# A change to a kernel

A Trainium2 kernel in raw Bass. Each change is traced through the code before it is run; then its result is given, and at the end why.

## The inputs

From the reference program:

~~~python
D_MODEL = 1024
BATCH = 1
SEQ = 512
DEPTH = 1
DEC_BATCH = 1
DEC_SEQ = 32
PAST_LEN = 256
CHUNK = 64
SSM_EXPAND = 2
D_INNER = SSM_EXPAND * D_MODEL
SSM_HEAD_DIM = 64
SSM_HEADS = D_INNER // SSM_HEAD_DIM
SSM_GROUPS = 8
SSM_HPG = SSM_HEADS // SSM_GROUPS
D_STATE = 128
SSM_CONV = 4
CONV_DIM = D_INNER + 2 * SSM_GROUPS * D_STATE
HEAD_DIM = 64
N_HEADS = D_MODEL // HEAD_DIM
N_KV_HEADS = 4
Q_PER_KV = N_HEADS // N_KV_HEADS
WINDOW = 128
PREV_CHUNKS = WINDOW // CHUNK
ROT_DIM = HEAD_DIM // 4
ROPE_THETA = 500000.0
D_FF = ((8 * D_MODEL // 3 + 255) // 256) * 256
FFN_CONV = 3
NORM_EPS = 1e-6
_IN_WIDTHS = (D_INNER, CONV_DIM, SSM_HEADS, N_HEADS * HEAD_DIM, N_KV_HEADS * HEAD_DIM, N_KV_HEADS * HEAD_DIM, 2 * D_MODEL)
IN_SPLITS = tuple(sum(_IN_WIDTHS[:i + 1]) for i in range(len(_IN_WIDTHS) - 1))
IN_WIDTH = sum(_IN_WIDTHS)
kernel_name = 'hybrid_ssd_swa_sink_convffn_stream_step'
~~~

The reference program's inputs, by name, type and shape:

~~~text
x_prompt: float32 [1, 512, 1024]
x_sample: float32 [1, 32, 1024]
cache_k: float32 [1, 1, 128, 4, 64]
cache_v: float32 [1, 1, 128, 4, 64]
state_ssm: float32 [1, 1, 32, 64, 128]
state_conv: float32 [1, 1, 3, 4096]
state_ffn_conv: float32 [1, 1, 2, 2816]
c_prompt: float32 [1, 1024]
c_sample: float32 [1, 1024]
w_ada: float32 [1, 1024, 6144]
b_ada: float32 [1, 6144]
norm_mix_pre: float32 [1, 1024]
norm_mix_post: float32 [1, 1024]
w_in: float32 [1, 1024, 9760]
ssm_conv_w: float32 [1, 4, 4096]
ssm_conv_b: float32 [1, 4096]
ssm_dt_bias: float32 [1, 32]
ssm_a_log: float32 [1, 32]
ssm_d: float32 [1, 32]
ssm_norm: float32 [1, 2048]
attn_sinks: float32 [1, 16]
w_ssm_out: float32 [1, 2048, 1024]
w_att_out: float32 [1, 1024, 1024]
w_out: float32 [1, 1024, 1024]
norm_ffn_pre: float32 [1, 1024]
norm_ffn_post: float32 [1, 1024]
w_ffn_in: float32 [1, 1024, 5632]
ffn_conv_w: float32 [1, 3, 2816]
ffn_conv_b: float32 [1, 2816]
w_ffn_out: float32 [1, 2816, 1024]
~~~

## The kernel

This version passes the check below. Parts that the changes do not touch are left out, as marked.

~~~python
from contextlib import ExitStack
import concourse.bass as bass
import numpy as np
from concourse import mybir
F32 = mybir.dt.float32
F32R = mybir.dt.float32r
ALU = mybir.AluOpType
ACT = mybir.ActivationFunctionType
AX = mybir.AxisListType
P = 128
D = 1024
KB = D // P
T, S = 512, 32
GAP = 4
S0 = T + GAP
TW = S0 + S
# ... lines 17 to 20 left out
KV, CH, WIN = 4, 64, 128
KEYS = WIN + CH
FT = 22
ATT_CHUNKS = T // CH
# ... lines 25 to 27 left out
SCAN = [(128 * c, 128) for c in range(T // 128)] + [(S0, S)]
# ... lines 29 to 35 left out
RANGES = [(0, T, 0), (S0, S, 1)]
# ... lines 37 to 42 left out
def build_layer(nc, i, o, scratch):
    top = ExitStack()
    def sb(stack, name, shape, dt=F32, side=None):
        return stack.enter_context(nc.sbuf_tensor(name, shape, dt, side=side))
    def sems(stack, names):
        return [stack.enter_context(nc.semaphore(n)) for n in names.split()]
    with top:
        psum = top.enter_context(nc.psum_tensor("psum", [P, 8, 512], F32))
        ident = sb(top, "ident", [P, P])
        ones = sb(top, "ones", [P, P])
        consts = sb(top, "consts", [P, 2])
        eps_c, one_c = consts[:, 0:1], consts[:, 1:2]
        vecs = sb(top, "vecs", [P, 4, KB])
        mod = sb(top, "mod", [P, 48, 2])
        gain = sb(top, "gain", [P, 2, KB, 2])
        gate = sb(top, "gate", [P, 2, KB, 2])
        c_silu = sb(top, "c_silu", [P, KB, CW])
        pick_rows = sb(top, "pick_rows", [P, 2])
        b_ada = sb(top, "b_ada", [P, 48])
        raw_w = [sb(top, f"raw_w{n}", [P, D]) for n in range(RAW_SLOTS)]
        w_hi = [sb(top, f"w_hi{n}", [P, KB, P], F32R) for n in range(HL_SLOTS)]
        w_lo = [sb(top, f"w_lo{n}", [P, KB, P], F32R) for n in range(HL_SLOTS)]
        hp_hi = sb(top, "hp_hi", [P, KB, TW], F32R)
        hp_lo = sb(top, "hp_lo", [P, KB, TW], F32R)
        def slot(s):
            return psum[:, 2 * s:2 * s + 2, 0:HW]
        class Stream:
            def __init__(self, stack, tag, sources, base, ready, following):
                self.own, self.src, self.base = len(sources), sources + following, base
                self.raw_ready, self.hl_ready = (RAW_SLOTS, HL_AHEAD) if ready else (0, 0)
                self.landed = sems(stack, " ".join(f"{tag}_landed{n}" for n in range(RAW_SLOTS)))
                self.hi_done, self.lo_done, self.used = sems(stack, f"{tag}_hi {tag}_lo {tag}_used")
# ... lines 75 to 94 left out
            def split_hi(self, act, n):
                if not self.splits(n):
                    return
                if n >= self.raw_ready:
                    act.wait_ge(self.landed[self.raw_slot(n)], 16 * self.landings(n))
                if n in self.wait_free:
                    sem, count = self.wait_free[n]
                    if count:
                        act.wait_ge(sem, count)
                elif n >= HL_SLOTS:
                    act.wait_ge(self.used, n - HL_SLOTS + 1)
                act.activation(flat(w_hi[self.hl_slot(n)]), raw_w[self.raw_slot(n)][:], ACT.Copy).then_inc(self.hi_done, 1)
# ... lines 107 to 117 left out
            def multiply(self, pe, out, hi, lo, first, last, done=None):
# ... lines 119 to 129 left out
                elif done is not None:
                    mm.then_inc(done, 1)
            def half(self, pe, out, n, k, hi, lo, h, done=None):
                if k == 0:
                    self.wait_split(pe, n)
                wh, wl = w_hi[self.hl_slot(n)][:, k, :], w_lo[self.hl_slot(n)][:, k, :]
                for j, (w, x) in enumerate(((wh, hi), (wh, lo), (wl, hi))):
                    mm = pe.matmul(out, w, x[:, k, h * HW:(h + 1) * HW], start=k == 0 and j == 0, stop=k == KB - 1 and j == 2)
                if k == KB - 1 and done is not None:
                    mm.then_inc(done, 1)
        def chain(sem):
            count = [0]
            def link(eng, ins):
                count[0] += 1
                ins.then_inc(sem, 1)
                eng.wait_ge(sem, count[0])
            return link
        def modulation_step(pe, bank, block, k):
            q = k % QUADS
            return pe.matmul(psum[CW * q:CW * (q + 1), bank, :], c_silu[:, k, :], block[:, k, :], start=k < QUADS,
                             stop=k >= KB - QUADS)
        def turn_rows(pe, bank, col, row):
            for b in range(ADA_W // P):
                mm = pe.matmul(psum[:, bank, col + 2 * b:col + 2 * b + 2], row[:, b * P:(b + 1) * P], pick_rows[:], start=True,
                               stop=True)
            return mm
# ... lines 156 to 161 stand in the diff
            return i["w_grp"][bass.ds(n * P, P), :]
        NK, NQ = 2, 8
        QK = NK + NQ
        DT, V0, G0 = QK, QK + 1, QK + 3
        NCH = G0 + GT
        w = Stream(top, "b", [i["w_qkv"][n] for n in range(G0)] + [group_chunk(n) for n in range(GT)],
                   0, False, [group_chunk(GT + n) for n in range(RAW_SLOTS)])
        with ExitStack() as st:
            CHUNK = KB // 2
            UP = [(SCALE1, 16), (SHIFT1, 0), (SCALE1 + 1, 24), (SHIFT1 + 1, 8)]
            MOD_BANK = [2, 3, 7, 7]
            FIRST = 2
            ada = [sb(st, f"ada{n}", [P, KB, ADA_W]) for n in range(len(UP))]
            mod_row = sb(st, "mod_row", [P, len(UP), ADA_W])
            x = sb(st, "x", [P, KB, TW])
            c_in = sb(st, "c_in", [P, KB, 2])
            c_th = sb(st, "c_th", [P, KB, 2])
            sq = [sb(st, f"sq{n}", [P, TW]) for n in range(2)]
            rstd = sb(st, "rstd", [P, TW])
            h = [sb(st, f"h{n}", [P, TW]) for n in range(2)]
            xr = [sb(st, f"xr{n}", [P, TW]) for n in range(2)]
            w_hi += [sb(st, f"wa_hi{n}", [P, KB, P], F32R) for n in range(FIRST)]
            w_lo += [sb(st, f"wa_lo{n}", [P, KB, P], F32R) for n in range(FIRST)]
            for n in range(FIRST):
                w.plan[n] = HL_SLOTS + n
                w.wait_free[FIRST + n] = (None, 0)
            (in_x0, in_x1, in_c, c_s, ada_done, row_s, turn_s, sq_s, root_s, dve_s, h_s, hi_s, sq_used, const_s,
             lo_s, add_s, pad_s, recip_s, xr_s, gain_s) = sems(
                st, "a_x0 a_x1 a_c a_silu a_ada_done a_row a_turn a_sq a_root a_dve a_h a_hi a_squsd a_const a_lo a_add a_pad"
                    " a_recip a_xr a_gain")
            in_ada = sems(st, " ".join(f"a_ada{n}" for n in range(2 * len(UP))))
# ... lines 193 to 195 left out
            with nc.Block(no_gpsimd_drain=True) as block:
# ... lines 197 to 216 left out
                def _(pool):
                    pool.memset(c_silu[:, :, 2:CW], 0.0).then_inc(pad_s, 1)
                    pool.memset(ones[:], 1.0).then_inc(const_s, 1)
                    pool.memset(h[0][:, T:S0], 0.0).then_inc(const_s, 1)
                    pool.memset(h[1][:, T:S0], 0.0).then_inc(const_s, 1)
                @block.scalar
                def _(act):
# ... lines 224 to 236 left out
                    w.split_hi(act, 0)
                    take_row(0)
                    w.split_hi(act, 1)
                    take_row(1)
                    act.wait_ge(const_s, 3)
                    for t in range(KB):
# ... lines 243 to 246 left out
                        for (a, b, s) in ((0, T, 0), (S0, TW, 1)):
# ... lines 248 to 255 left out
                        if t in (CHUNK + 1, CHUNK + 3):
                            w.split_hi(act, 2 + (t - CHUNK - 1) // 2)
# ... lines 258 to 340 left out
        with ExitStack() as loop_st:
# ... lines 342 to 345 left out
            att = ExitStack()
            loop_st.enter_context(att)
            kw = sb(att, "kw", [P, KV, KEYS])
            vw0 = sb(att, "vw0", [P, 256])
            vw1 = sb(att, "vw1", [CH, 256])
            sink = sb(att, "sink", [P, 2 * KV])
            sc = sb(att, "sc", [P, 2 * KV, KEYS])
            mx = sb(att, "mx", [P, 2 * KV])
            nmx = sb(att, "nmx", [P, 2 * KV])
            sm = sb(att, "sm", [P, 2 * KV])
            es = sb(att, "es", [P, 2 * KV])
            rden = sb(att, "rden", [P, 2 * KV])
            pt0 = [sb(att, f"pt0{n}", [P, 2, P]) for n in range(KV)]
            pt1 = [sb(att, f"pt1{n}", [CH, 2, P]) for n in range(KV)]
            oc = sb(att, "oc", [P, KB, CH])
            q_loop = sb(att, "q_loop", [P, KB, CH])
# ... lines 362 to 367 left out
            def load_keys(sp, sem, g):
                keys = scratch["k"][:, :, g * CH:g * CH + KEYS]
                for dst, src in ((q_loop[:], scratch["q"][g]), (kw[0:64, :, 0:KEYS], keys), (kw[64:128, :, 0:KEYS], keys)):
                    sp.dma_start(dst, src).then_inc(sem, 16)
            def load_values(sp, sem, g):
                sp.dma_start(vw0[:], scratch["v"][g * CH:g * CH + WIN, :]).then_inc(sem, 16)
                sp.dma_start(vw1[:], scratch["v"][g * CH + WIN:g * CH + WIN + CH, :]).then_inc(sem, 16)
            class Values:
# ... lines 376 to 383 left out
                def turn(self, pe, kv):
                    n, m, bank = self.n, 2 * self.n, self.bank + kv % 2
                    pe.wait_ge(self.pn_s, 2 * KV * self.turn_no + 2 * kv + 2)
                    if kv >= 2:
                        pe.wait_ge(self.pe_s, KV * self.turn_no + kv - 1)
                    for par in range(2):
                        pe.transpose(psum[:, bank, par * P:par * P + m], sc[0:m, 2 * kv + par, 0:WIN], ident[0:m, 0:m])
                        mm = pe.transpose(psum[0:n, bank, 256 + par * P:256 + par * P + m], sc[0:m, 2 * kv + par, WIN:WIN + n],
                                          ident[0:m, 0:m])
                    mm.then_inc(self.pt_s, 1)
                def values(self, pe):
                    n, m = self.n, 2 * self.n
                    pe.wait_ge(self.pe_s, KV * (self.turn_no + 1))
                    for kv in range(KV):
                        for par in range(2):
                            pe.matmul(psum[64 * par:64 * par + 64, 7, kv * m:kv * m + m], vw0[:, 64 * kv:64 * kv + 64],
                                      pt0[kv][:, par, 0:m], start=kv == 0, stop=False, skip_group_check=True)
                    for kv in range(KV):
                        for par in range(2):
                            mm = pe.matmul(psum[64 * par:64 * par + 64, 7, kv * m:kv * m + m], vw1[0:n, 64 * kv:64 * kv + 64],
                                           pt1[kv][0:n, par, 0:m], start=False, stop=True, skip_group_check=True)
                    mm.then_inc(self.pv_s, 1)
                def evac_out(self, act):
                    n, r = self.n, self.turn_no
# ... lines 408 to 413 stand in the diff
                    sp.dma_start(dst, oc[:, :, 0:self.n]).then_inc(self.out_s, 16)
            class SampleAttention(Values):
                def __init__(self, stack, tag, rows, q):
                    self.n, self.q, self.turn_no, self.bank = rows, q, 0, 4
                    self.all = sems(stack, " ".join(f"{tag}_{x}" for x in (
                        "keys_in scores scores_read maxima exps normed turned turned_read values out_read stored order").split()))
                    (self.in_s, self.s_s, self.se_s, self.nm_s, self.ex_s, self.pn_s, self.pt_s, self.pe_s, self.pv_s,
                     self.oc_s, self.out_s, self.dv_s) = self.all
                def scores(self, pe, kv):
                    n, m = self.n, 2 * self.n
                    if kv == 0:
                        pe.wait_ge(self.in_s, ATT_IN)
                    if kv >= 2:
                        pe.wait_ge(self.se_s, kv - 1)
                    for par in range(2):
                        rows = slice(64 * par, 64 * par + 64)
                        mm = pe.matmul(psum[0:m, 4 + 2 * (kv % 2) + par, 0:WIN + n], self.q[rows, 2 * kv:2 * kv + 2, :].rearrange("p a b -> p (a b)"),
                                       kw[rows, kv, 0:WIN + n], start=True, stop=True)
                    mm.then_inc(self.s_s, 1)
                def evac_scores(self, dve, kv):
                    n, m = self.n, 2 * self.n
                    dve.wait_ge(self.s_s, kv + 1)
                    dve.tensor_scalar(sc[0:m, 2 * kv:2 * kv + 2, 0:WIN + n], psum[0:m, 4 + 2 * (kv % 2):6 + 2 * (kv % 2), 0:WIN + n],
                                      HD ** -0.5, None, ALU.mult).then_inc(self.se_s, 1)
# ... lines 438 to 463 left out
            class PromptAttention(Values):
                def __init__(self, stack, tag, q):
                    self.n, self.q, self.turn_no, self.bank = CH, q, 0, 6
                    self.all = sems(stack, " ".join(f"{tag}_{x}" for x in (
                        "keys_in values_in scores maxima exps normed turned turned_read values out_read stored order zeroed sinks_in").split()))
                    (self.in_s, self.vin_s, self.s_s, self.nm_s, self.ex_s, self.pn_s, self.pt_s, self.pe_s, self.pv_s,
                     self.oc_s, self.out_s, self.dv_s, self.zero_s, self.sink_s) = self.all
                def first_key(self):
                    return max(WIN - CH * self.turn_no, 0)
                def scores(self, pe, kv):
# ... lines 474 to 476 left out
                    if kv == 0 and r >= 1:
                        pe.wait_ge(self.oc_s, r)
# ... lines 479 to 519 left out
            with ExitStack() as st:
# ... lines 521 to 540 left out
                AT = G0 + 2
                (in_s, init_s, evac_s, rot_s, rope_s, out_s0, out_s1, copy_s, acs_s, tr_s, dtp_s, sc_s,
                 dve_s, e_s) = sems(
                    st, "b_in b_init b_evac b_rot b_rope b_out0 b_out1 b_copy b_acs b_tr b_dtp b_sc b_dve b_e")
                ada_in = sems(st, "b_ada_in0 b_ada_in1")
                acs_out, tok_s = sems(st, "b_acs_out b_tok")
                at = SampleAttention(st, "s", S, sb(st, "q_sample", [P, KB, S]))
                vt_s, v_s, row_done, row_s, turn_s, bias_s = sems(st, "b_vt b_v b_rowdone b_row b_turn b_bias")
                out_s = [out_s0, out_s1]
                def q_dst(t):
                    return scratch["q"][0:ATT_CHUNKS, :, t, :].rearrange("c p k -> p c k")
                with nc.Block(no_gpsimd_drain=True) as block:
                    @block.sync
                    def _(sp):
# ... lines 555 to 558 left out
                        sp.dma_start(scratch["k"][:, 0:2, 0:WIN], zeros[0:64, :].rearrange("p (a b) -> p a b", a=2)).then_inc(copy_s, 16)
                        sp.dma_start(scratch["k"][:, 2:4, 0:WIN], zeros[0:64, :].rearrange("p (a b) -> p a b", a=2)).then_inc(copy_s, 16)
                        sp.dma_start(scratch["v"][0:WIN, :], zeros[:]).then_inc(copy_s, 16)
                        sp.dma_start(scratch["k"][:, :, WIN + T:], zeros[0:64, 0:KV * CH].rearrange("p (a b) -> p a b", a=KV)).then_inc(copy_s, 16)
                        sp.dma_start(scratch["v"][WIN + T:, :], zeros[0:CH, :]).then_inc(copy_s, 16)
                        for t in range(0, KB, 4):
                            sp.dma_start(scratch["q"][ATT_CHUNKS, :, t:t + 4, :], zeros[:].rearrange("p (a b) -> p a b", a=4)).then_inc(copy_s, 16)
                        sp.dma_start(scratch["att"][:, :, T:S0], zeros[:, 0:KB * GAP].rearrange("p (a b) -> p a b", a=KB)).then_inc(copy_s, 16)
                        sp.dma_start(scratch["ks"][:, :, 0:WIN], i["cache_k"]).then_inc(copy_s, 16)
                        sp.dma_start(scratch["vs"][0:WIN, :], i["cache_v"]).then_inc(copy_s, 16)
                        for j in range(NK):
                            for a in range(2):
                                kv = 2 * j + a
                                sp.dma_start(o["k_s"][64 * kv:64 * kv + 64, 0:WIN - S], i["cache_k"][:, kv, S:WIN]).then_inc(copy_s, 16)
                        sp.dma_start(o["v_s"][0:WIN - S, :], i["cache_v"][S:WIN, :]).then_inc(copy_s, 16)
# ... lines 574 to 577 left out
                        for n in range(RAW_SLOTS + HL_SLOTS, NCH):
# ... lines 579 to 587 left out
                            if j < QK:
                                sp.wait_ge(rope_s, j + 1)
                                r = qk_rot[j % 2]
                                if j < NK:
                                    for a in range(2):
                                        rows, kv = slice(64 * a, 64 * a + 64), 2 * j + a
                                        sp.dma_start(scratch["k"][:, kv, WIN:WIN + T], r[rows, 0:T]).then_inc(out_s[j % 2], 16)
                                        sp.dma_start(scratch["ks"][:, kv, WIN:WIN + S], r[rows, S0:TW]).then_inc(out_s[j % 2], 16)
                                    sp.dma_start(o["k_p"][P * j:P * j + P, :], r[:, T - WIN:T]).then_inc(out_s[j % 2], 16)
                                    sp.dma_start(o["k_s"][P * j:P * j + P, WIN - S:WIN], r[:, S0:TW]).then_inc(out_s[j % 2], 16)
                                else:
                                    t = j - NK
                                    sp.dma_start(q_dst(t), r[:, 0:T].rearrange("p (c k) -> p c k", k=CH)).then_inc(out_s[j % 2], 16)
                                    sp.dma_start(scratch["qs"][:, t, :], r[:, S0:TW]).then_inc(out_s[j % 2], 16)
                        sp.wait_ge(v_s, 2)
                        sp.dma_start(scratch["v"][WIN:WIN + T, :].rearrange("(a p) d -> p a d", p=P), v_sb[:, 0:4, :]).then_inc(copy_s, 16)
                        sp.dma_start(scratch["vs"][WIN:WIN + S, :], v_sb[0:S, 4, :]).then_inc(copy_s, 16)
                        sp.dma_start(o["v_p"], v_sb[:, 3, :]).then_inc(copy_s, 16)
                        sp.dma_start(o["v_s"][WIN - S:WIN, :], v_sb[0:S, 4, :]).then_inc(copy_s, 16)
                        sp.wait_ge(acs_s, 1)
                        sp.dma_start(scratch["acs"], acs[:]).then_inc(acs_out, 16)
                        for s in out_s:
                            sp.wait_ge(s, 96 + 32 * (NQ // 2))
                        sp.wait_ge(copy_s, 16 * (n_copy + 4))
                        load_attention(sp, at.in_s, S, at.q, scratch["qs"], scratch["ks"], scratch["vs"][0:WIN, :], scratch["vs"][WIN:WIN + S, :])
                        sp.dma_start(sink[:], i["sinks_s"]).then_inc(at.in_s, 16)
                        for n in range(NCH, NCH + RAW_SLOTS):
                            w.load(sp, n)
# ... lines 616 to 623 stand in the diff
                        pool.memset(raw[:, :, 0:LEAD], 0.0).then_inc(init_s, 1)
                        pool.memset(acs[:], 0.0).then_inc(init_s, 1)
                        pool.memset(edt[:], 0.0).then_inc(init_s, 1)
                        pool.memset(tok_all[:], 0.0).then_inc(init_s, 1)
                        for n in range(2 * HL_SLOTS, NCH + HL_AHEAD):
                            w.split_lo(pool, n)
                        w.all_split(pool)
                    @block.scalar
                    def _(act):
                        def take_rows(p):
                            for j in range(2):
                                act.wait_ge(row_done, 2 * p + j + 1)
                                act.activation(late_row[:, 2 - 2 * p + j, :], psum[:, 4 + j, :], ACT.Copy).then_inc(row_s, 1)
                        for n in range(NCH):
                            if n >= HL_SLOTS:
                                w.split_hi(act, n + 2)
                            if n == AT + 3:
                                at.evac_out(act)
                            act.wait_ge(w.used, n + 1)
                            if n < QK:
                                if n >= 2:
                                    act.wait_ge(rope_s, n - 1)
                                act.activation(halves(qk[n % 2][:]), slot(n % 2), ACT.Copy).then_inc(evac_s, 1)
                            elif n == DT:
# ... lines 648 to 655 left out
                            elif n < G0:
# ... lines 657 to 660 left out
                            else:
# ... lines 662 to 668 left out
                                if n == AT - 1:
                                    take_rows(1)
                                if n == AT + 1:
# ... lines 672 to 674 left out
                                if n == AT + 2:
# ... lines 676 to 678 left out
                    def _(dve):
# ... lines 680 to 682 left out
                        for n in range(QK):
                            dve.wait_ge(evac_s, n + 1)
                            if n >= 2:
                                dve.wait_ge(out_s[n % 2], 96 + 32 * ((n - 2) // 2))
# ... lines 687 to 701 left out
                        for j in range(2):
                            dve.wait_ge(vt_s, j + 1)
                            dve.tensor_copy(v_sb[:, 0:4, j * P:(j + 1) * P], psum[:, 4 + j, :].rearrange("p (a c) -> p a c", a=4))
                            dve.tensor_copy(v_sb[0:S, 4, j * P:(j + 1) * P], psum[0:S, 6 + j, 0:P]).then_inc(v_s, 1)
# ... lines 706 to 720 left out
                    def _(pe):
                        for n in range(NCH):
                            if n >= 2:
                                pe.wait_ge(evac_s, n - 1)
                            for k in range(KB):
# ... lines 726 to 729 left out
                                    pe.wait_ge(evac_s, n)
                                    pe.wait_ge(rope_s, QK)
                                    pe.wait_ge(row_s, 2)
                                    for a, (c0, L) in enumerate(SCAN):
                                        out = psum[0:L, 4 + j, a * P:a * P + P] if a < 4 else psum[0:L, 6 + j, 0:P]
                                        mm = pe.transpose(out, qk[(n - 1) % 2][:, c0:c0 + L], ident[:])
                                    mm.then_inc(vt_s, 1)
                                if n == DT + 1 and k == 2:
                                    pe.wait_ge(rope_s, QK - 1)
                                    pe.wait_ge(ada_in[0], 64)
                                    for j in range(2):
                                        for kk in range(KB):
                                            mm = modulation_step(pe, 4 + j, ada_g1[j], kk)
                                        mm.then_inc(row_done, 1)
                                if n == AT - 1 and k == 4:
                                    pe.wait_ge(v_s, 2)
                                    pe.wait_ge(ada_in[1], 64)
                                    for j in range(2):
                                        for kk in range(KB):
                                            mm = modulation_step(pe, 4 + j, ada_g1[j], kk)
                                        mm.then_inc(row_done, 1)
                                if n == AT + 1 and k == 1:
                                    pe.wait_ge(tok_s, 1)
                                    pe.wait_ge(bias_s, 1)
# ... lines 754 to 760 stand in the diff
                                    at.values(pe)
                            for j in {HL_SLOTS: range(HL_SLOTS)}.get(n, range(n - 1, n)):
                                if not HL_SLOTS <= n <= QK:
                                    break
                                if j == 0:
                                    pe.wait_ge(in_s, 96)
                                pe.wait_ge(evac_s, j + 1)
                                if j >= 2:
                                    pe.wait_ge(rope_s, j - 1)
                                for hh in range(2):
                                    mm = pe.matmul(psum[:, 4 + 2 * (j % 2) + hh, 0:HW], rot[:], qk[j % 2][:, hh * HW:(hh + 1) * HW],
                                                   start=True, stop=True)
                                mm.then_inc(rot_s, 1)
                            if n == AT:
                                pe.wait_ge(sc_s, 6)
                                pe.wait_ge(rope_s, QK)
                                for ci, (c0, L) in enumerate(SCAN):
                                    for a, src in enumerate((dt, edt, nacs)):
                                        mm = pe.transpose(psum[0:L, 7, 96 * ci + 32 * a:96 * ci + 32 * a + 32],
                                                          src[:, c0:c0 + L], ident[0:32, 0:32])
                                mm.then_inc(tr_s, 1)
                                for j in (2, 3, 0, 1):
                                    if j < 2:
# ... lines 784 to 789 left out
            with ExitStack() as st:
# ... lines 791 to 807 left out
                (conv_s, tap_s, th_s, silu_s, eb_s, cdec_s, tr_s, xd_s, bt_s, w_s, xt_s, dif_s, dece_s, y_s, ds_s,
                 ye_s, hst_s, evac_s, yout_s, gout_s, acsb_s, dve_s, h0_s, cbe_s, cout_s, ctx_s, last_in) = sems(st, names)
# ... lines 810 to 817 left out
                def load_decay(sp, g):
                    sp.dma_start(acs_b[:], scratch["acs"][g * HPG:(g + 1) * HPG, :].unsqueeze(0)
# ... lines 820 to 823 left out
                def store_y(sp, g):
                    sp.wait_ge(yout_s, g + 1)
                    sp.dma_start(scratch["y"][g * P:(g + 1) * P, :], y[:].rearrange("p a b -> p (a b)")).then_inc(gout_s, 16)
                def sync_group(sp, g):
# ... lines 828 to 843 left out
                    at.store(sp, scratch["att"][:, :, g * CH:(g + 1) * CH])
# ... lines 845 to 882 left out
                def act_group(act, g):
                    at.turn_no = g
                    def tap(t):
                        act.wait_ge(ctx_s, g + 1)
                        if g >= 1:
# ... lines 888 to 890 left out
                            elif t >= 2:
# ... lines 892 to 925 left out
                    w.split_hi(act, GT * g + 2)
# ... lines 927 to 930 left out
                    w.split_hi(act, GT * g + 3)
# ... lines 932 to 945 left out
                    w.split_hi(act, GT * g + 4)
# ... lines 947 to 950 left out
                    w.split_hi(act, GT * g + 5)
# ... lines 952 to 957 left out
                    w.split_hi(act, GT * g + 6)
# ... lines 959 to 966 left out
                    w.split_hi(act, GT * g + 7)
# ... lines 968 to 993 left out
                def dve_group(dve, g, link):
# ... lines 995 to 1049 left out
                    dve.tensor_copy(raw[:, 0:4, LEAD + S0 - 3:LEAD + S0],
# ... lines 1051 to 1228 left out
                with nc.Block(no_gpsimd_drain=True) as block:
                    @block.sync
                    def _(sp):
# ... lines 1232 to 1246 left out
                        sp.wait_ge(at.out_s, 16 * GROUPS)
# ... lines 1248 to 1255 left out
                    def _(act):
                        w.split_hi(act, 1)
# ... lines 1258 to 1262 left out
                    def _(dve):
                        link = chain(dve_s)
                        dve.memset(y[:, :, T:S0], 0.0)
# ... lines 1266 to 1273 left out
            att.close()
# ... lines 1275 to 1277 left out
        with ExitStack() as st:
            G1, A0 = 0, 4
            N1 = A0 + KB
# ... lines 1281 to 1295 left out
            free_s, = sems(st, "o_free")
# ... lines 1297 to 1312 left out
            with ExitStack() as ms:
# ... lines 1314 to 1326 left out
                (in_c, yn_s, yhi_s, ylo_s, th_s, m_s, dve_s, ahi_s, alo_s, alo_pool, ev_s, sq_s, add_s, ss_s, root_s, rec_s,
                 mhi_s, mlo_s) = sems(
                    ms, "m_c m_yn m_yhi m_ylo m_th m_m m_dve m_ahi m_alo m_alop m_ev m_sq m_add m_ss m_root m_rec m_mhi m_mlo")
                in_att = sems(ms, " ".join(f"m_att{n}" for n in range(6)))
                in_y = sems(ms, " ".join(f"m_y{n}" for n in range(Y_SLOTS)))
# ... lines 1332 to 1338 left out
                with nc.Block(no_gpsimd_drain=True) as block:
                    @block.sync
                    def _(sp):
                        def load_y(g):
                            sp.dma_start(flat(yl[g % Y_SLOTS]), scratch["y"][g * P:(g + 1) * P, :]).then_inc(in_y[g % Y_SLOTS], 16)
                        def load_att(t):
                            if t >= 6:
                                wait_att_lo(sp, max(n for n in range(t) if AL_BUF[n] == AL_BUF[t]))
                            sp.dma_start(al[t], scratch["att"][:, t, :]).then_inc(in_att[AL_BUF[t]], 16)
# ... lines 1348 to 1370 left out
                    def _(pool):
# ... lines 1372 to 1379 left out
                        for n in range(A0):
# ... lines 1381 to 1383 left out
                        w.split_lo(pool, A0)
                        att_lo(6)
                        w.split_lo(pool, A0 + 1)
# ... lines 1387 to 1389 left out
                        for m in range(2, GROUPS):
                            w.split_lo(pool, A0 + m)
                            y_lo(m)
                        for n in range(A0 + GROUPS, O0 + HL_SLOTS):
                            w.split_lo(pool, n)
                    @block.scalar
                    def _(act):
# ... lines 1397 to 1421 left out
                        w.split_hi(act, 1)
                        att_hi(0)
                        square(0)
                        act.wait_ge(w.used, G1 + 1)
                        act.activation(halves(mrg[:, KB - 1, :]), slot(0), ACT.Tanh, scale=0.5).then_inc(ev_s, 1)
                        w.split_hi(act, 2)
                        att_hi(1)
                        y_root(0)
                        square(1)
                        att_hi(2)
                        att_hi(3)
                        w.split_hi(act, 3)
                        att_hi(4)
                        att_hi(5)
                        y_root(1)
                        gate_tanh(0, 1, slot(1))
                        w.split_hi(act, A0)
                        gate_tanh(1, 2, slot(0))
                        att_hi(6)
                        y_hi(0)
                        square(2)
                        w.split_hi(act, A0 + 1)
                        att_hi(7)
                        gate_tanh(2, 3, slot(1))
                        y_root(2)
                        y_hi(1)
                        square(3)
                        for m in range(GROUPS):
                            if m + 3 < GROUPS:
                                y_root(m + 3)
                            w.split_hi(act, A0 + m + 2)
                            if m + 2 < GROUPS:
                                y_hi(m + 2)
                            if m + 4 < GROUPS:
                                square(m + 4)
                        def merged_hi(t):
                            act.wait_ge(m_s, KB + t + 1)
                            act.activation(hp_hi[:, t, :], mrg[:, t, :], ACT.Copy, scale=0.5).then_inc(mhi_s, 1)
                        for n in range(20):
                            if n in (17, 18, 19):
                                for t in range(2 * (n - 17), 2 * (n - 16)):
                                    merged_hi(t)
                            w.split_hi(act, N1 + n + 2)
                            if n % 3 == 2 and n < 15:
                                gate_tanh(n // 3 + AHEAD, N1 + n, slot(2))
                        merged_hi(6)
                        w.split_hi(act, O0 + 1)
                        merged_hi(7)
                    @block.vector
                    def _(dve):
                        link = chain(dve_s)
                        def add_squares(g):
                            dve.wait_ge(sq_s, g + 1)
                            if g >= 2:
                                dve.wait_ge(ss_s, g - 1)
                            dve.tensor_tensor(sq_sum[g % 2][:], sq[:, 0, :], sq[:, 1, :], ALU.add).then_inc(add_s, 1)
                        def gated(m):
                            if m == KB - 1:
                                dve.wait_ge(ev_s, 1)
                            dve.wait_ge(w.used, A0 + m + 1)
# ... lines 1482 to 1517 left out
                        for m in range(KB):
# ... lines 1519 to 1521 left out
                            elif m == KB - 1:
# ... lines 1523 to 1526 left out
                            link(dve, dve.scalar_tensor_tensor(out=halves(tmp[0][:]), in0=halves(ths[m % AHEAD]), scalar=1.0, in1=slot(m % 2),
                                                               op0=ALU.add, op1=ALU.mult))
                            dve.tensor_tensor(mrg[:, m, :], mrg[:, m, :], tmp[0][:], ALU.add).then_inc(m_s, 1)
                            dve.wait_ge(m_s, 8 + m + 1)
                        merged_lo(KB - 1)
                        dve.wait_ge(mlo_s, KB)
                    @block.tensor
                    def _(pe):
                        def tile(s, hi, lo, sums=None, at=None):
                            for k in range(KB):
                                w.multiply(pe, slot(s), hi[:, k, :], lo[:, k, :], k == 0, k == KB - 1)
                                if k == at:
                                    sum_squares(sums)
                        def sum_squares(g):
                            pe.wait_ge(add_s, g + 1)
                            if g >= 2:
                                pe.wait_ge(yn_s, 2 * (g - 1))
                            for hh in range(2):
                                mm = pe.matmul(sum_slot(g)[:, hh, :], ones[:], sq_sum[g % 2][:, hh * HW:(hh + 1) * HW],
                                               start=True, stop=True)
                            mm.then_inc(ss_s, 1)
                        tile(0, hp_hi, hp_lo)
                        tile(1, hp_hi, hp_lo, 0, 2)
                        pe.wait_ge(ev_s, 1)
# ... lines 1551 to 1557 stand in the diff
                            else:
                                pe.wait_ge(m_s, m - 1)
                            for k in range(KB):
                                if m == 0:
                                    wait_att_lo(pe, k)
                                w.multiply(pe, att_slot(m), hq_hi[:, k, :], hq_lo[:, k, :], k == 0, k == KB - 1)
                                if (m, k) in SUMS:
                                    sum_squares(SUMS[m, k])
                        for m in range(KB):
                            if m == 0:
                                pe.wait_ge(m_s, KB)
                            elif m >= 2:
                                pe.wait_ge(m_s, KB + m - 1)
                            for k in range(16):
                                if m == 0:
                                    pe.wait_ge(ylo_s, k + 1)
                                w.multiply(pe, slot(m % 2), wide_hi[:, k, :], wide_lo[:, k, :], k == 0, k == 15)
                            if m + AHEAD < KB:
                                if m == 0:
                                    pe.wait_ge(yn_s, 2 * GROUPS)
                                else:
                                    pe.wait_ge(th_s, m + AHEAD)
                                tile(2, hp_hi, hp_lo)
                        pe.wait_ge(m_s, 2 * KB - 1)
# ... lines 1582 to 1589 left out
            with ExitStack() as ms:
# ... lines 1591 to 1602 left out
                HALF_RANGES = [[(0, HW, 0)], [(HW, T - HW, 0), (S0, S, 1)]]
# ... lines 1604 to 1609 left out
                (add_s, ev_s, sqo_s, oss_s, sqx_s, ssx_s, root_s, x_s, h_s, hhi_s, dve_s, hlo_s) = sems(
                    ms, "o_add o_ev o_sqo o_oss o_sqx o_ssx o_root o_x o_h o_hhi o_dve o_hlo")
                x_in = sems(ms, " ".join(f"o_xin{n}" for n in range(4)))
                in_ada = sems(ms, " ".join(f"o_ada{n}" for n in range(4)))
                row_done, row_s, turn_s = sems(ms, "o_rowdone o_row o_turn")
                ROW_BANK = (5, 7, 1, 3)
                with nc.Block(no_gpsimd_drain=True) as block:
# ... lines 1617 to 1674 left out
                    def _(act):
# ... lines 1676 to 1709 left out
                        w.split_hi(act, O0 + 2)
                        out_tile(0, 0)
                        out_tile(0, 1)
                        w.split_hi(act, O0 + 3)
                        out_tile(1, 0)
                        out_tile(1, 1)
                        for m in range(2, KB):
                            w.split_hi(act, O0 + m + 2)
# ... lines 1718 to 1722 left out
                        w.split_hi(act, F0 + 2)
# ... lines 1724 to 1728 left out
                        w.split_hi(act, F0 + 3)
# ... lines 1730 to 1742 left out
                        w.split_hi(act, F0 + 4)
# ... lines 1744 to 1748 left out
                        w.split_hi(act, F0 + 5)
# ... lines 1750 to 1828 left out
                    def _(pe):
# ... lines 1830 to 1834 left out
                        def x_squares(c):
                            h, t = divmod(c, KB)
                            pe.wait_ge(sqx_s, c + 1)
                            sums(X_BANK[h], sqx[c % 4], t == 0, t == KB - 1).then_inc(ssx_s, 1)
# ... lines 1839 to 1856 left out
                        for m in range(2, KB):
                            pe.wait_ge(ev_s, evicted(1, m - 2))
                            for k in range(KB):
                                w.half(pe, psum[:, 2 * (m % 2) + 1, 0:HW], O0 + m, k, hp_hi, hp_lo, 1, free_s)
                                if (m, k) == (2, 3):
                                    out_squares(0)
                                elif (m, k) == (4, 3):
                                    x_squares(2)
                                elif (m, k) == (5, 3):
                                    x_squares(7)
                            if m < 4:
                                row_steps(m)
                            if m == 3:
                                x_squares(0)
                                x_squares(1)
                            elif m == 4:
                                pe.wait_ge(ev_s, evicted(0, KB - 1))
                                for a in range(2):
                                    pe.wait_ge(row_s, a + 1)
                                    mm = turn_rows(pe, 0, 8 * a, mod_row[:, a, :])
                                mm.then_inc(turn_s, 1)
                                for c in range(3, 7):
                                    x_squares(c)
                        def ffn_bank(n):
                            f, up = divmod(n, 2)
                            return 2 * (2 * up + f % 2)
                        for n in range(4):
                            for k in range(KB):
# ... lines 1885 to 1898 stand in the diff
                                row_steps(6)
                                row_steps(7)
                        pe.wait_ge(row_s, 4)
                        for k in range(KB):
                            pe.wait_ge(hlo_s, KB + k + 1)
                            for n in range(3):
                                w.half(pe, psum[:, ffn_bank(n) + 1, 0:HW], F0 + n, k, hq_hi, hq_lo, 1, w.used)
                        for k in range(KB):
                            w.half(pe, psum[:, ffn_bank(3) + 1, 0:HW], F0 + 3, k, hq_hi, hq_lo, 1, w.used)
                        w.block = (F0 + 4) * KB
            tile_s, = sems(st, "z_tile")
            wide_hi = sb(st, "wide_hi", [P, FT - KB, TW], F32R)
            wide_lo = sb(st, "wide_lo", [P, FT - KB, TW], F32R)
            with ExitStack() as ms:
                fpar = sb(ms, "fpar", [P, FT, 6])
                fr = [sb(ms, f"fr{n}", [P, LEAD + TW]) for n in range(2)]
                fst = sb(ms, "fst", [P, FT, 4])
                cvf = [tmp[1], tmp[2]]
                (in_s, fe_s, fcv_s, fth_s, fsl_s, ff_s, fhi_s, flo_s, fst_s, dve_s, z_s, o_s) = sems(
                    ms, "f_in f_e f_cv f_th f_sl f_f f_fhi f_flo f_st f_dve f_z f_o")
                sl = [sb(ms, f"fs{n}", [P, TW]) for n in range(2)]
                def split_ahead(split, eng, n):
                    if n < 2:
                        split(eng, F0 + 6 + n)
                    elif n >= 5:
# ... lines 1924 to 1926 left out
                with nc.Block(no_gpsimd_drain=True) as block:
# ... lines 1928 to 1947 left out
                    def _(act):
# ... lines 1949 to 1952 left out
                        for n in range(2 * FT):
                            split_ahead(w.split_hi, act, n)
# ... lines 1955 to 1970 left out
                    def _(dve):
# ... lines 1972 to 1977 left out
                        for f in range(FT):
                            dve.wait_ge(fe_s, f + 1)
                            r, c = fr[f % 2], cvf[f % 2]
                            link(dve, dve.tensor_copy(r[:, LEAD + S0 - 2:LEAD + S0], fpar[:, f, 4:6]))
# ... lines 1982 to 2014 left out
            with ExitStack() as ms:
                sq = [sb(ms, f"zsq{n}", [P, TW]) for n in range(2)]
                rs0 = sb(ms, "zrs", [P, TW])
                ev_s, sq_s, ss_s, root_s, y_s, dve_s, o_s = sems(ms, "z_ev z_sq z_ss z_root z_y z_dve z_o")
                fo = sb(ms, "fo", [P, KB, TW])
                sq_sum = sb(ms, "zsum", [P, TW])
                (add_s, gated_s, rec_s, part_s, sq7_s, fo7_s, turn_s, scaled_s, y_pool) = sems(
# ... lines 2022 to 2024 left out
                with nc.Block(no_gpsimd_drain=True) as block:
# ... lines 2026 to 2047 left out
                    def _(act):
                        n = 3
                        for m in range(LAST):
                            while n < FT and (n - 3 + 1) * KB <= (m + 1) * FT:
                                w.split_hi(act, Z0 + n)
# ... lines 2053 to 2063 left out
                        for p, (c0, L, bank, sbank) in enumerate(PARTS):
                            act.wait_ge(part_s, p + 1)
                            act.activation(sq[1][:, c0:c0 + L], psum[:, bank, 0:L], ACT.Square).then_inc(sq7_s, 1)
                            for g, (a, b) in enumerate(((c0, min(c0 + L, S0)), (S0, c0 + L))):
# ... lines 2068 to 2144 left out
def kernel(**inputs):
# ... lines 2146 to 2151 left out
    x[:, :, S0:] = a["x_sample"][0].T.reshape(KB, P, S).transpose(1, 0, 2)
# ... lines 2153 to 2155 left out
    at = np.cumsum([0, inner, conv_dim, n_heads, 1024, 256, 256, 2048])
# ... lines 2157 to 2183 left out
    pos[S0:] = 256 + np.arange(S)
# ... lines 2185 to 2193 left out
    sinks = np.repeat(sk.transpose(1, 0, 2).reshape(2, 2 * KV), CH, axis=0)
    sinks_s = np.concatenate([np.repeat(sk.transpose(1, 0, 2).reshape(2, 2 * KV), S, axis=0)] * 2, axis=0)
# ... lines 2196 to 2213 left out
    inner_dram = dict(q=(ATT_CHUNKS + 1, P, KB, CH), qs=(P, KB, S), k=(64, KV, WIN + T + CH), ks=(64, KV, WIN + S), v=(WIN + T + CH, 256),
                      vs=(WIN + S, 256), acs=(32, TW), att=(P, KB, TW), y=(GROUPS * P, 2 * TW))
# ... lines 2216 to 2219 left out
    scratch = {n: nc.dram_tensor(f"mem_{n}", s, F32, kind="Internal").ap() for n, s in inner_dram.items()}
    build_layer(nc, i, o, scratch)
# ... lines 2222 to 2236 left out
    return (rows(slice(0, T)), rows(slice(S0, TW)), state_out(got["ssm_p"]), conv_out(got["conv_p"]), kv_out(got["k_p"].T),
            kv_out(got["v_p"]), ffn_out(got["ffn"][:, :, 0:2]), state_out(got["ssm_s"]), conv_out(got["conv_s"]),
            kv_out(got["k_s"].T), kv_out(got["v_s"]), ffn_out(got["ffn"][:, :, 2:4]))
~~~

## The check

Each version is built for the chip and then run in the instruction-level simulator with its race detector on. The run must end, and the outputs must be finite and agree with the reference within bounds. A version can fail by a data race, a semaphore race, a deadlock, NaN or inf, wrong values, a read of memory that it has not written, or a refusal by the build. The simulator fills memory that was never written with NaN and refuses most reads of bytes that still belong to an earlier tile. The race detector takes semaphore waits and drains, with what follows from them, as order. Queue order serves between TensorE's matmuls and transposes, except in the row-tile case below; on another engine it does not order a compute instruction's write after an earlier compute instruction's read, whatever the distance. It also counts as data races, when nothing orders them, two engines on one PSUM bank and 32-partition quadrant, reads included; two matmuls from different row tiles of one tiling mode into one bank and quadrant; and two Pool instructions in which different Q7 cores both read or both write the same 16 partitions, the cores being counted from each operand's start partition. A wait on an engine's compute instruction covers its earlier compute instructions. Most reads of SBUF or PSUM bytes last written under another tensor's name are refused, padding included.

## Change 1, to the kernel above

~~~diff
--- before.py
+++ after.py
@@ -156,6 +156,7 @@
         def add_bias(dve, first, count, bank, col=0):
             return dve.tensor_tensor(mod[:, first:first + count, :], psum[:, bank, col:col + 2 * count].rearrange("p (a b) -> p a b", b=2),
                                      bcast_mid(b_ada[:, first:first + count], 2), ALU.add)
+        sample_out, = sems(top, "sample_out")
         late_st = ExitStack()
         late_row = sb(late_st, "late_row", [P, 4, ADA_W], side="right")
         def group_chunk(n):
@@ -408,6 +409,8 @@
                     act.wait_ge(self.pv_s, r + 1)
                     if r >= 1:
                         act.wait_ge(self.out_s, 16 * r)
+                    elif n == CH:
+                        act.wait_ge(sample_out, 16)
                     act.activation(oc[:, :, 0:n], psum[:, 7, 0:8 * n].rearrange("p (a b) -> p a b", a=8), ACT.Copy).then_inc(self.oc_s, 1)
                 def store(self, sp, dst):
                     sp.wait_ge(self.oc_s, self.turn_no + 1)
@@ -616,8 +619,8 @@
                         w.all_landed(sp)
                         sp.wait_ge(ada_in[1], 64)
                         sp.wait_ge(acs_out, 16)
-                        at.store(sp, scratch["att"][:, :, S0:TW])
-                        sp.wait_ge(at.out_s, 16)
+                        sp.wait_ge(at.oc_s, 1)
+                        sp.dma_start(scratch["att"][:, :, S0:TW], oc[:, :, 0:S]).then_inc(sample_out, 16)
                     @block.gpsimd
                     def _(pool):
                         pool.memset(zeros[:], 0.0).then_inc(init_s, 1)
@@ -754,7 +757,7 @@
                                 if n == AT + 1 and k in (1, 3):
                                     for kv in (k - 1, k):
                                         at.scores(pe, kv)
-                                u = (n - AT - 2) * KB + k - 5
+                                u = (n - AT - 2) * KB + k - 7
                                 if u in (0, 1, 3, 5):
                                     at.turn(pe, (u + 1) // 2)
                                 elif u == 7:
@@ -1551,7 +1554,7 @@
                         tile(0, hp_hi, hp_lo, 1, 4)
                         pe.wait_ge(th_s, 1)
                         tile(1, hp_hi, hp_lo)
-                        SUMS = {(0, 0): 2, (0, 7): 3, (1, 7): 4, (3, 0): 5, (4, 1): 6, (5, 2): 7}
+                        SUMS = {(0, 0): 2, (1, 3): 3, (2, 4): 4, (3, 5): 5, (4, 6): 6, (6, 0): 7}
                         for m in range(KB):
                             if m < 2:
                                 pe.wait_ge(th_s, m + 2)
@@ -1885,14 +1888,15 @@
                                 if n == 0:
                                     pe.wait_ge(hlo_s, k + 1)
                                 w.half(pe, psum[:, ffn_bank(n), 0:HW], F0 + n, k, hq_hi, hq_lo, 0)
-                                if n == 0 and k == 4:
+                                if (n, k) == (1, 5):
                                     out_squares(1)
+                                elif (n, k) == (2, 5):
+                                    x_squares(8)
+                                    x_squares(9)
                             if n == 1:
                                 pe.wait_ge(ev_s, len(OUT))
                                 row_steps(4)
                                 row_steps(5)
-                                x_squares(8)
-                                x_squares(9)
                             elif n == 2:
                                 for c in range(10, 16):
                                     x_squares(c)
~~~

### Trace

1. The hunks in order.
 - Hunk 1: new semaphore `sample_out` on the `top` stack.
 - Hunk 2: `evac_out` gains `elif n == CH: act.wait_ge(sample_out, 16)` before the write of `oc`.
 - Hunk 3: the sample store on sync becomes a wait on `at.oc_s`, then a DMA from `oc[:, :, 0:S]` to `scratch["att"][:, :, S0:TW]` with `sample_out` += 16. The wait on `at.out_s` at the block's end goes.
 - Hunk 4: the sample turns and values shift by two k steps (`k - 5` to `k - 7`); banks 4, 5 and 7.
 - Hunk 5: `SUMS` moves the sums of squares 3 to 7 to later (m, k); `ss_s`, `add_s`, `yn_s`.
 - Hunk 6: `out_squares(1)` moves from (0, 4) to (1, 5), and `x_squares(8)`, `x_squares(9)` from the end of n = 1 to (2, 5).

2. Hunks 1 to 3: can the prompt's first `evac_out` overwrite `oc` while the sample store still reads it? For the sample, `self.n` = S = 32, so neither branch waits, and `oc` has no earlier reader there. For the prompt, n = CH = 64 and `turn_no` = 0, so the `elif` holds and ScalarE waits for 16. Only one DMA increments `sample_out`, by 16, and the Trainium skill's DMA page states that the full 16 means that all data landed. At r = 1 the wait is `self.out_s` >= 16, and the r = 0 store sits behind the evacuation that waited. `oc` belongs to `att`, which closes only after the loop block, so its bytes stay owned. The increment of `oc_s` comes from the evacuation itself, so the DMA reads finished bytes. This closes.

3. Who orders the sample store before `load_att` reads `scratch["att"][:, t, :]`, columns S0 to TW included? ScalarE passes `sample_out` >= 16, then increments the prompt's `oc_s`. The sync engine stores behind that, and waits `at.out_s` for `16 * GROUPS` before the block ends. The chain is complete. The prompt stores write columns `g * CH` onward, below S0 = 516 for the eight groups of 64, so they are disjoint.

4. Hunk 4: do all turns and the values still run? The splits `GT * g + 2` to `GT * g + 7` in `act_group`, six per group, give GT = 6. Then NCH = G0 + 6, and the last n is G0 + 5 = AT + 3. At n = AT + 2, k = 7, u = 0. At n = AT + 3, u = 8 + k - 7 = k + 1, so u = 1, 3, 5, 7 at k = 0, 2, 4, 6. All four turns and `at.values` run. ScalarE's `at.evac_out` at n = AT + 3 waits `pv_s` >= 1. Does PE need ScalarE beyond that point to get there? PE at n = AT + 3 waits `evac_s` >= AT + 2, and that wait needs chunks up to AT + 1 only, and the split of AT + 3 was issued by ScalarE at iteration AT + 1. The softmax, and the reads of turned scores, stand partly in lines left out; nothing printed makes them wait on a later PE step. The banks are unchanged and only later in time, with no added reader.

5. Hunk 5, the producers and consumers. PE's `sum_squares(g)` waits `add_s` >= g + 1 and, for g >= 2, `yn_s` >= 2(g - 1), and its last matmul increments `ss_s`. ScalarE's loop is:
`if m + 3 < GROUPS: y_root(m + 3)`, then `w.split_hi(act, A0 + m + 2)`, then `y_hi`, `square(m + 4)`.
So the split of A0 + m + 2 stands on ScalarE's in-order queue behind `y_root(m + 3)`. PE's attention tile m multiplies chunk A0 + m, since four `tile` calls use chunks 0 to 3 first and each tile takes KB blocks.

6. Does each root's sum precede the tile that needs the split behind it?
 - m = 0: `y_root(3)` precedes the split of A0 + 2, used by tile 2. Sum 3 stands at (1, 3), in tile 1. It closes.
 - m = 1: `y_root(4)` precedes the split of A0 + 3, used by tile 3. Sum 4 at (2, 4). It closes.
 - m = 2: `y_root(5)` precedes the split of A0 + 4. Sum 5 at (3, 5), before tile 4. It closes.
 - m = 3: `y_root(6)` precedes the split of A0 + 5. Sum 6 at (4, 6), before tile 5. It closes.
 - m = 4: 4 + 3 = 7 < 8, so `y_root(7)` precedes the split of A0 + 6, used by tile 6. Sum 7 now stands at (6, 0).

7. Can sum 7 at (6, 0) be issued before tile 6 needs its weights? The loop body runs `w.multiply(pe, att_slot(m), ...)` for (6, 0) first, and only then `if (m, k) in SUMS: sum_squares(SUMS[m, k])`. The multiply at k = 0 reads `w_hi` and `w_lo` of chunk A0 + 6 = 10, so it must wait for that split. The split waits on ScalarE's queue behind `y_root(7)`. The body of `y_root` is left out, but the printed chain is `sq_sum`, the matmul with `ones` into `sum_slot(g)`, `ss_s`, then the root named for the same g. The root of group 7 cannot be taken before `ss_s` reaches 8. PE counts `ss_s` = 7 after sum 6 and stands at the multiply before the eighth.

8. Does another path free it? No other printed call splits chunk 10's hi part: each n is split once, and `split_hi` stands only on ScalarE. The Pool `split_lo` for A0 + 6 supplies only the low part. No other call makes sum 7: sums 0 and 1 ride on `tile`, and 2 to 7 on `SUMS`. In the old table sum 7 stood at (5, 2), one tile ahead of the split that depends on it. The circle is PE (6, 0) multiply, ScalarE split of A0 + 6, `y_root(7)`, `ss_s` = 8, PE `sum_squares(7)` after that same multiply.

9. Hunk 6 in brief: `out_squares(1)` and `x_squares(8)`, `x_squares(9)` move later among PE calls, still before `x_squares(10)` at the end of n = 2, so the order of c holds. Their banks and the ScalarE waits on them are in lines left out, so whether those moves close cannot be settled from what is printed.

10. Forecast: the new store is ordered by `sample_out`, and the shifted turns all run. The circle at (6, 0) is met on every schedule, since PE and ScalarE each take their own waits in program order. The run should stop in the merge block with PE waiting for chunk A0 + 6 and ScalarE for the eighth `ss_s`. The one reservation is the unseen bodies of `multiply` and `y_root`.

Verdict before the run: it deadlocks (chance of passing: 4 in 100).

### Result

The version deadlocked.

~~~text
DeadlockException: Deadlock detected!
simulate(): machine quiescent with 34 timeline(s) still parked — deadlock:
  core 0 I-8908: parked on SemWait { wait: SyncWait { sync_type: semaphore, id: 222, ant_name: Some("m_lo"), wait_mode: sem_ge_imm, wait_value: Some(10), wait_reg: None }, receive_overhead_ns: 0 }
  core 0 I-9006: parked on SemWait { wait: SyncWait { sync_type: semaphore, id: 221, ant_name: Some("m_hi"), wait_mode: sem_ge_imm, wait_value: Some(10), wait_reg: None }, receive_overhead_ns: 35 }
  core 0 I-9184: parked on SemWait { wait: SyncWait { sync_type: semaphore, id: 238, ant_name: Some("m_ss"), wait_mode: sem_ge_imm, wait_value: Some(8), wait_reg: None }, receive_overhead_ns: 4 }
[cut]
~~~

## Trying a fix

Steps 6 to 8 found this circle. `m_ss` >= 8 is ScalarE's wait for sum 7; `m_hi` >= 10 is the tenth hi split counted, chunk A0 + 6; `m_lo` >= 10 likely follows from it. The rest is cut. Sum 7 must be issued before tile 6.

~~~diff
--- before.py
+++ after.py
@@ -1555,5 +1555,5 @@
                         pe.wait_ge(th_s, 1)
                         tile(1, hp_hi, hp_lo)
-                        SUMS = {(0, 0): 2, (1, 3): 3, (2, 4): 4, (3, 5): 5, (4, 6): 6, (6, 0): 7}
+                        SUMS = {(0, 0): 2, (1, 3): 3, (2, 4): 4, (3, 5): 5, (4, 6): 6, (5, 7): 7}
                         for m in range(KB):
                             if m < 2:
~~~

At (5, 7) the eighth `ss_s` increment precedes the first multiply of tile 6, so `y_root(7)` and the split of A0 + 6 can proceed. Tile 5 needs only chunk A0 + 5, split before that root, and sum 7 keeps its order after sum 6. No count or space changes. The remaining risk is a fault that the deadlock hid in the moved `out_squares(1)` and `x_squares` calls, whose banks and ScalarE waits are left out. Chance of passing: 72 in 100.

The patched version passed the check.

The pass confirms that sum 7 in tile 5 opens the circle, and that nothing it hid fails the check; the patched version was not run on a chip. The patch cures the fault and gives up only the move past tile 5: (5, 7) is still later than (5, 2), which would open this circle too (not run). Reading `m_hi` as chunk A0 + 6 assumed chunk 0 split beforehand, and the `m_lo` reading was a guess at left-out lines. Hunk 6 was not tested alone.

## Why change 1 failed

The case turns on program order on two queues: a sum that ScalarE awaits ahead of a split has to be issued before TensorE's first multiply with that split's chunk. The rule comes from the code's waits. Before the change, the `SUMS` entry `(5, 2): 7` protected these lines. The Trainium skill's PSUM page adds that ScalarE is strict FIFO and that matmuls start in program order, so a chip would hang too (not run).

The trace in hindsight. The forecast was right. Steps 6 to 8 decided it and hold. Steps 5 to 8 rested on the left-out bodies of `multiply` and `y_root`; the `m_ss` wait supports the guess about `y_root`. Step 9 left the moved `out_squares(1)` and `x_squares` calls open, and step 4 the softmax. The patched version keeps hunks 1 to 4 and 6 in place, and the other entries of `SUMS` as the change set them, so all of these passed the check together.

To carry over. When a matmul that feeds another engine is moved later in TensorE's order, list what that engine's in-order queue holds behind its wait, and check that TensorE needs none of it, directly or through another engine, at or before the new place, including a multiply in the same trip.
